# A change to a kernel

A Trainium2 kernel in raw Bass. Each change is traced through the code before it is run; then its result is given, and at the end why.

## The inputs

From the reference program:

~~~python
D_MODEL = 1024
BATCH = 1
SEQ = 512
DEPTH = 2
GRID_W = 64
CTX_LEN = 256
N_MIXERS = 2
N_ATTN_LAYERS = (DEPTH + N_MIXERS - 1) // N_MIXERS
N_RET_LAYERS = DEPTH // N_MIXERS
HEAD_DIM = 64
N_HEADS = D_MODEL // HEAD_DIM
N_KV_HEADS = N_HEADS // 4
GQA_GROUP = N_HEADS // N_KV_HEADS
WINDOW = 128
ATTN_BLOCK = 128
ATTN_PROJ = (N_HEADS + 2 * N_KV_HEADS) * HEAD_DIM
RET_HEADS = D_MODEL // 256
RET_QK_DIM = D_MODEL // RET_HEADS
RET_V_DIM = 2 * D_MODEL // RET_HEADS
RET_VWIDTH = 2 * D_MODEL
RET_CHUNK = 128
RET_PROJ = 2 * D_MODEL + 2 * RET_VWIDTH
D_FF = -(-8 * D_MODEL // (3 * 256)) * 256
ROPE_BASE = 10000.0
EPS = 1e-6
NEG_INF = -1e30
N_GROUPS = 4
GROUP_W = D_MODEL // N_GROUPS
HEADS = 4
HEAD_DIM_2 = GROUP_W // HEADS
CHUNK = 128
DIFF_QK = HEAD_DIM_2 // 2
ROT_HALF = DIFF_QK // 2
ROPE_THETA = 10000.0
Q_BLOCK = 128
D_FF_2 = 2816
G_AU, G_AV, G_BX, G_BB, G_BC, G_CF, G_DQ, G_DK, G_DV = range(9)
IN_COLS = 9 * GROUP_W
KV_COL0 = G_DK * GROUP_W
def setup_inputs(seed=0):
    out = dict(first_inputs(seed))
    for name, value in second_inputs(seed + 1).items():
        if name != "x":
            out[name + "_2"] = value
    return out
def setup_inputs(seed=0):
    import zlib
    import numpy as np
    out = dict(_drawn_inputs(seed))
    spreads = {}
    factors = {'norm1_g': 6.986,
     'norm2_g': 5.839,
     'attn_q_norm': 8.0,
     'attn_k_norm': 8.0,
     'attn_sink': 8.0,
     'ret_gn_g': 8.0,
     'norm1_g_2': 5.331,
     'norm2_g_2': 26.606,
     'gmlp_bs_2': 64.0,
     'lambda_q1_2': 41.89,
     'lambda_k1_2': 5.937,
     'lambda_q2_2': 119.643,
     'lambda_k2_2': 8.0,
     'subln_g_2': 200.0,
     'final_g_2': 23.787,
     'gmlp_ws_2': 2.704}
    for name, (base, spread) in spreads.items():
        noise = np.random.default_rng([zlib.crc32(name.encode()), seed]).standard_normal(out[name].shape)
        drawn = base * np.exp(spread * noise) if base else spread * noise
        out[name] = jnp.asarray(drawn.astype(out[name].dtype))
    for name, factor in factors.items():
        out[name] = (out[name] * factor).astype(out[name].dtype)
    return out
~~~

## The kernel

This version passes the check below. Parts that the changes do not touch are left out, as marked.

~~~python
from contextlib import ExitStack
import concourse.bass as bass
from concourse import mybir
import numpy as np
ALU = mybir.AluOpType
ACT = mybir.ActivationFunctionType
F32 = mybir.dt.float32
F32R = mybir.dt.float32r
BF16 = mybir.dt.bfloat16
AX = mybir.AxisListType.X
P = 128
D = 1024
KT = D // P
S = 512
L = 256
T = S + L
FF = 2816
FT = FF // P
CH = 2
FC = FT // CH
NV = 6 * D // P
NA = 6 * D // 512
# ... lines 23 to 25 left out
DUNIT = FC * P
# ... lines 27 to 31 left out
class Signals:
# ... lines 33 to 40 left out
    def up(self, name, event, by=1):
        h = self.handle(name)
        self.n[name] += by
        self.values[name, event] = self.n[name]
        return h, by
    def __call__(self, name, event):
        v = self.values[name, event] if self.final else self.values.get((name, event), 1)
        return self.handle(name), v
def plan_units():
    units, first = [], {}
    def add(key, tensor, indices, n):
        first[key] = len(units)
        units.extend((tensor, i, n) for i in indices)
    def ffn(l):
        for ch in range(CH):
            add(("up", l, ch), f"win{l}", range(2 * ch * FC, 2 * (ch + 1) * FC), UNIT)
            add(("down", l, ch), f"wdn{l}", range(ch * KT, (ch + 1) * KT), DUNIT)
    add("qkv", "wqkv", range(12), UNIT)
    add(("out", 0), "wo0", range(KT), UNIT)
    ffn(0)
    add("ret", "wret", range(64), UNIT)
    ffn(1)
    for l in (2, 3):
        add(("zin", l), f"zin{l}", range(18), UNIT)
        add(("out", l), f"zout{l}", range(KT), UNIT)
        ffn(l)
    return units, first
class Memory:
    def __init__(self, nc, ctx):
# ... lines 70 to 77 left out
        self.MOD = t("MOD", [P, 4, NV, 2])
# ... lines 79 to 81 left out
        self.ADB = t("ADB", [P, 4, NV])
# ... lines 83 to 87 left out
        self.CW = t("CW", [P, 2, FT, 3])
        self.FG = t("FG", [P, KT])
        self.PS = [ctx.enter_context(nc.psum_tensor(f"PS{b}", [P, 1024], F32)) for b in range(4)]
        self.LT = [self.MOD[:, 3, 4 * i:4 * i + 4, :].rearrange("p a b -> p (a b)") for i in range(4)]
        self.acc, self.tr = self.PS[3][:, 0:512], self.PS[3][:, 512:512 + 2 * NV]
# ... lines 93 to 97 left out
        self.feed_forward()
# ... lines 99 to 105 left out
            n *= s
        out = self.nc.alloc_sbuf_tensor_at(name, shape, dt, offset=self.top)
        self.top += (n + 31) // 32 * 32
        return out
    def first_ada(self):
        t = self.tile
        self.AR0 = [t(f"AR0{i}", [P, 4, 512]) for i in range(2)]
        self.EV0 = t("EV0", [P, 512])
    def feed_forward(self):
        t = self.tile
        self.WK = [t(f"WK{i}", [P, T]) for i in range(3)]
# ... lines 117 to 124 stand in the diff
        self.RI = t("RI", [P, T])
    def attention(self):
        t = self.tile
        kc = L + S + 2 * P
        self.aQ = t("aQ", [P, 8, T])
        self.aK = t("aK", [P, 4, 2, kc], F32R)
        self.aMKB = t("aMKB", [P, 4, 3 * P], BF16)
        self.aV = t("aV", [P, 8, L])
        top = self.top
        self.aRAW = [t(f"aR{i}", [P, T]) for i in range(2)]
        self.aSQ = t("aSQ", [P, T])
# ... lines 136 to 194 left out
        self.top = top
        self.dQS = t("dQS", [P, 2, 2 * P])
        self.dP = [[t(f"dP{m}{i}", [P, T]) for i in range(3 - m)] for m in range(2)]
        self.dPT = [t(f"dPT{i}", [P, 6, P]) for i in range(2)]
        self.OD = t("OD", [P, 2, T])
        self.dNM = t("dNM", [P, 8, 2])
        self.dRL = t("dRL", [P, 8, 2])
def bank(ps, m):
    return ps[m // 2][:, 512 * (m % 2):512 * (m % 2) + 512]
def flat(t, a, b):
# ... lines 205 to 210 stand in the diff
        PE.wait_ge(*on("w_lo", u))
        if after:
            PE.wait_ge(*on(*after))
        hi, lo = src
        for k in range(nk):
            if ready:
                PE.wait_ge(*on(ready[0], (*ready[1:], k)))
            for i, (w, h) in enumerate(((WH, hi), (WH, lo), (WL, hi))):
                for a, b, _ in segs:
                    mm = PE.matmul(dst[:, a:b], w[u % 2][:, k * P:(k + 1) * P], h[:, k, a:b],
                                   start=(k == 0 and i == 0), stop=(k == nk - 1 and i == 2))
        mm.then_inc(*on.up("product", u))
    def product_rows(u, nk, k0, width, tiles, dst, first, last, ready=None):
        PE.wait_ge(*on("w_lo", u))
        for m in tiles:
            for k in range(nk):
                if ready and m == tiles[0]:
# ... lines 228 to 232 left out
    def ada_sum(l, nb, buf, before):
        for half in range(2):
            PE.wait_ge(*on(f"ada_load{half}", (l, nb)))
            if half == 0 and before is not None:
                PE.wait_ge(*on("ada_copied", before))
            for q in range(4):
                mm = PE.matmul(M.acc[32 * q:32 * q + 32, :], M.CAC[:, l // 2, 4 * half + q, :], buf[half][:, q, :],
                               start=(half == 0), stop=(half == 1))
            mm.then_inc(*on.up("ada_sum", (l, nb, half)))
    def ada_turn(l, nb, ev):
        PE.wait_ge(*on("ada_copied", (l, nb)))
        for s in range(4):
            mm = PE.matmul(M.tr[:, nb * 8 + 2 * s:nb * 8 + 2 * s + 2], ev[:, s * P:(s + 1) * P], M.SEL[:, :],
                           start=True, stop=True)
        mm.then_inc(*on.up("ada_turned", (l, nb)))
    def before_part(l, nb):
        return (l, nb - 1) if nb else (l - 1, NA - 1) if l else None
# ... lines 250 to 258 left out
        for k in range(KT):
            PE.wait_ge(*on("squared", (tag, k)))
            for a, b, _ in segs:
                mm = PE.matmul(PS[2][:, a:b], M.ONE[:, :], M.WK[k % 2][:, a:b], start=(k == 0), stop=(k == KT - 1))
            if k < KT - 1:
                mm.then_inc(*on.up("square_taken", (tag, k)))
        mm.then_inc(*on.up("mean_square", tag))
    def project(l, segs):
        u = FIRST["out", l]
        if l == 0:
            PE.wait_ge(*on("o_lo", (5, 1)))
# ... lines 270 to 276 stand in the diff
            up, down = FIRST["up", l, ch], FIRST["down", l, ch]
            for j in range(FC):
                jj = ch * FC + j
                if j:
                    free = (gate, (l, jj - 1)), ("up_taken", (l, jj - 1))
                elif ch:
                    free = ("x_down", (l, 0, KT - 2)), ("x_down", (l, 0, KT - 1))
# ... lines 284 to 295 stand in the diff
                product(down + m, PS[m % 2], (M.DH, M.DL), FC, segs, after, ("d_lo", l, ch) if m == 0 else None)
    def attention():
        u = FIRST["qkv"]
        buf = (flat(M.aV, 0, 8).rearrange("p (a n) -> p a n", a=4), M.aAR)
        for n in range(10):
            half = n % 2
            product(u + n, PS[half], (HH, HL), KT, ALL, ("q_squared", n - 2) if n > 1 else None,
                    ("h_lo", "0a") if n == 0 else None)
            if n < 8:
                ada_sum(0, A0 + n, buf, (0, A0 + n - 1))
            PE.wait_ge(*on("q_squared", n))
# ... lines 307 to 310 left out
            if n < 8:
                ada_turn(0, A0 + n, M.aKF)
        PE.wait_ge(*on("rms", ("q", 9)))
        for half in range(2):
            product_rows(u + 10 + half, 4, 4 * half, L, range(6), lambda m: bank(PS, m)[:, 0:L], half == 0, half == 1)
# ... lines 316 to 318 left out
        for b in range(6):
# ... lines 320 to 322 left out
            for step in range(16 + 4):
# ... lines 324 to 356 left out
                if n >= 0 and n % 2 == 0:
# ... lines 358 to 364 left out
                    for k in range(nk):
                        for g in range(2):
                            v0 = (2 * p + g) * 64
                            mm = PE.matmul(PS[3][64 * g:64 * g + 64, 512 + j * P:512 + (j + 1) * P],
                                           M.aV[:, k if k < 2 else b + k, v0:v0 + 64], M.aPT[t % 2][:, g * nk + k, :],
                                           start=(k == 0), stop=(k == nk - 1))
                    mm.then_inc(*on.up("a_values", (b, t)))
    def retention():
        vb = [bank(PS, m) for m in range(6)]
        PE.wait_ge(*on("table", "retention"))
        for h in range(4):
# ... lines 376 to 417 left out
            for n in range(4):
                half = n % 2
# ... lines 420 to 422 left out
                for v in range(2):
                    for k in range(4):
                        if n == 0 and v == 0:
                            PE.wait_ge(*on("y_lo", (h, k)))
                        for i, (wt, y) in enumerate(((WH, M.rYH), (WH, M.rYL), (WL, M.rYH))):
                            col = (v * 4 + k) * P
                            mm = PE.matmul(PS[half][:, 512 * v:512 * v + 512], wt[half][:, col:col + P], y[:, k, :],
# ... lines 430 to 524 left out
            PE.wait_ge(*on("o_squared", (l, t)))
            PE.wait_ge(*on("d_out", (l, last, 1)))
            PE.wait_ge(*on("d_turned", (l, last, 7)))
            for a, b, _ in segs:
                mm = PE.matmul(PS[2 + t][:, a:b], M.dBD[:, :], (M.dP[0][0], M.dP[0][1])[t][:, a:b], start=True, stop=True)
            mm.then_inc(*on.up("o_square_sum", (l, t)))
    PE.wait_ge(*on("c_ready", 0))
    for nb in range(A0):
        ada_sum(0, nb, M.AR0, before_part(0, nb))
        ada_turn(0, nb, M.EV0)
    mean_square("0a", ALL, False)
# ... lines 536 to 552 stand in the diff
    COPY, SQUARE, IDENT, EXP = ACT.Copy, ACT.Square, ACT.Identity, ACT.Exp
    def refill(u):
        if u >= len(UNITS):
            return
        n = UNITS[u][2]
        AC.wait_ge(*on(f"load{u % 2}", u))
        if u > 1:
            AC.wait_ge(*on("product", u - 2))
        AC.activation(M.WH[u % 2][:, 0:n], M.WR[u % 2][:, 0:n], COPY).then_inc(*on.up("w_hi", u))
    def ada_copy(l, nb, ev):
        AC.wait_ge(*on("ada_sum", (l, nb, 1)))
        if nb:
            AC.wait_ge(*on("ada_turned", (l, nb - 1)))
        AC.activation(ev, M.acc, COPY).then_inc(*on.up("ada_copied", (l, nb)))
    def rsqrt(tag, dst, var, tmp, ready):
        AC.wait_ge(*on(*ready))
        AC.activation(dst, var, ACT.Abs_reciprocal_sqrt, bias=M.EPSC[:, 0:1]).then_inc(*on.up("rsqrt", tag))
        AC.wait_ge(*on("rsqrt", tag))
        AC.activation(tmp, dst, SQUARE, scale=0.5 ** 0.5).then_inc(*on.up("rsqrt_half", tag))
# ... lines 572 to 578 left out
    def norm(tag, l, which, segs):
        n = segs[-1][1]
        rsqrt(tag, M.RI[:, 0:n], PS[2][:, 0:n], M.RS[:, 0:n], ("mean_square", tag))
        for k in range(KT):
# ... lines 583 to 588 left out
            for a, b, j in segs:
                i = AC.activation(HH[:, k, a:b], t[:, a:b], IDENT, bias=MOD[:, l, 24 * which + k, j:j + 1])
            i.then_inc(*on.up("h_hi", (tag, k)))
    def project(l, tag, n):
        u = FIRST["out", l]
        for m in range(KT):
            refill(u + m + 2)
            AC.wait_ge(*on("x_out", (l, m)))
            if m > 1:
                AC.wait_ge(*on("square_summed", (tag, m - 2)))
            square(tag, m, n)
# ... lines 600 to 613 stand in the diff
                if l < 2:
                    AC.activation(SG[:, 0:n], PS[0][:, 0:n], ACT.Silu).then_inc(*on.up("gate_taken", (l, jj)))
                else:
                    AC.activation(SG[:, 0:n], PS[0][:, 0:n], COPY, scale=M.CW[:, l - 2, jj, 1:2]).then_inc(*on.up("conv_mid", (l, jj)))
                    AC.wait_ge(*on("gate_taken_conv", (l, jj)))
                    AC.activation(SG[:, 0:n], SG[:, 0:n], ACT.Silu).then_inc(*on.up("gate_silu", (l, jj)))
                refill(u + 3)
                AC.wait_ge(*on("up_taken", (l, jj)))
                AC.activation(M.DH[:, j, 0:n], HF[:, 0:n], COPY).then_inc(*on.up("d_hi", (l, jj)))
            for m in range(KT):
                refill(down + m + 2)
                if ch == CH - 1 and tag:
                    AC.wait_ge(*on("x_down", (l, ch, m)))
                    if m > 1:
                        AC.wait_ge(*on("square_summed", (tag, m - 2)))
                    square(tag, m, n)
    def attention():
        u = FIRST["qkv"]
        AC.wait_ge(*on("aMKB", 1))
        for n in range(10):
            half, raw = n % 2, M.aRAW[n % 2]
# ... lines 635 to 637 left out
            AC.activation(raw[:, :], PS[half][:, 0:T], COPY).then_inc(*on.up("q_raw", n))
            AC.activation(M.aSQ[:, :], PS[half][:, 0:T], SQUARE).then_inc(*on.up("q_squared", n))
            refill(u + n + 2)
            if n < 8:
                ada_copy(0, A0 + n, M.aKF[:, 0:512])
            rsqrt(("q", n), M.aRI[:, :], PS[2][:, 0:T], M.aSQ[:, :], ("q_square_sum", n))
            AC.wait_ge(*on("q_normed", n))
            if n == 8:
                AC.wait_ge(*on("ada_turned", (0, NA - 1)))
# ... lines 647 to 654 left out
            for g in range(2):
                own, other = slice(64 * g, 64 * g + 64), slice(64 - 64 * g, 128 - 64 * g)
                kg = M.aK[:, 2 * half + g, :, :]
                for i, (a, b, z) in enumerate(((0, L, 0), (L, T, P))):
                    AC.activation(kg[own, 0, a + z:b + z], M.aKF[own, a:b], COPY).then_inc(*on.up("k_hi", (half, g, i)))
                    AC.activation(kg[other, 1, a + z:b + z], M.aKF[own, a:b], COPY).then_inc(*on.up("k_hi2", (half, g, i)))
# ... lines 661 to 665 left out
        def stack(b, step):
            q0 = b * P
            for g in range(2):
                own = slice(64 * g, 64 * g + 64)
                dst = M.aQS[:].rearrange("p (t g) n -> p g t n", g=2)
                AC.activation(dst[own, g], M.aQ[own, :, q0:q0 + P], COPY).then_inc(*on.up("q_hi", (b, g)))
        AC.wait_ge(*on("aV_odd", 5))
        AC.wait_ge(*on("q_t1", 9))
        stack(0, None)
        for b in range(6):
            nk = 5 if b < 4 else 2
            w, nb = nk * P, min(nk, 4)
            for step in range(16 + 4):
                n = step
                if n < 16:
# ... lines 681 to 683 left out
                    AC.activation(M.aP[n % 3][:, 0:w + 1], PS[n % 2][:, 0:w + 1], EXP, bias=M.aNM[:, n:n + 1], scale=0.125,
                                  accum_out=M.aRSM[:, n:n + 1]).then_inc(*on.up("a_exp", (b, n)))
                if step == 15 and b < 5:
                    AC.wait_ge(*on("a_scores", (b, 15)))
                    stack(b + 1, b)
# ... lines 689 to 703 left out
    def retention():
        vb = [bank(PS, m) for m in range(6)]
        for h in range(4):
# ... lines 707 to 712 left out
            for e in range(2):
                refill(u + 6 + e)
                AC.wait_ge(*on("product", u + 4 + e))
                AC.activation(M.rG[:, e, :], PS[e][:, 512:1024], ACT.Silu).then_inc(*on.up("r_gate", (h, e)))
# ... lines 717 to 735 left out
            AC.activation(M.rG[:, 2, :], PS[3][:, 0:512], ACT.Silu).then_inc(*on.up("r_gate", (h, 2)))
# ... lines 737 to 739 left out
            AC.activation(M.rG[:, 3, :], PS[3][:, 512:1024], ACT.Silu).then_inc(*on.up("r_gate", (h, 3)))
# ... lines 741 to 745 left out
    def mixers(l):
# ... lines 747 to 767 left out
        for q, t in enumerate((T1, T2)):
            mm = nt // 2
            AC.activation(t[:, 0:mm * L], flat(M.AV, q * mm, (q + 1) * mm), SQUARE).then_inc(*on.up("av_squared", (l, q)))
# ... lines 771 to 798 left out
        for b in range(3 if n > S else 2):
            nm = 6 if b < 2 else 2
            w = nm * P
            for step in range(8 + 3):
                i = step
                if i < 8:
                    for mp in range(2):
# ... lines 806 to 810 left out
                        AC.activation(M.dP[mp][i % (3 - mp)][:, 0:w], PS[mp][:, 0:w], EXP, bias=M.dNM[:, i, mp:mp + 1],
                                      scale=32 ** -0.5, accum_out=M.dRL[:, i, mp:mp + 1]).then_inc(*on.up("d_exp", (l, b, i, mp)))
# ... lines 813 to 837 left out
    AC.activation(M.CAC[:, :, :, 0:2], M.CIN[:, :, :, :], ACT.Silu).then_inc(*on.up("c_ready", 0))
    AC.wait_ge(*on("step", "abs"))
    AC.activation(M.LT[0], M.LT[1], EXP, scale=-1.0).then_inc(*on.up("decay_exp", 0))
    for nb in range(A0):
        ada_copy(0, nb, M.EV0[:, :])
# ... lines 843 to 851 left out
    feed_forward(0, 1, "1a")
# ... lines 853 to 857 left out
    feed_forward(1, 2, None)
    AC.wait_ge(*on("x_down", (1, CH - 1, KT - 1)))
# ... lines 860 to 862 left out
    for l in (2, 3):
# ... lines 864 to 868 left out
        feed_forward(l, 3 if l == 2 else None, "3a" if l == 2 else "final")
# ... lines 870 to 872 left out
def vector_program(VE, M, on, FIRST, UNITS):
    PS, X, HH, HL, MOD, SCL = M.PS, M.X, M.HH, M.HL, M.MOD, M.SCL
    def refill(u):
        if u >= len(UNITS):
            return
        n = UNITS[u][2]
        VE.wait_ge(*on("w_hi", u))
        VE.tensor_tensor(M.WL[u % 2][:, 0:n], M.WR[u % 2][:, 0:n], M.WH[u % 2][:, 0:n].bitcast(F32),
                         ALU.subtract).then_inc(*on.up("w_lo", u))
    def step(ins, event):
        ins.then_inc(*on.up("step", event))
        VE.wait_ge(*on("step", event))
    def ada_finish(l, part, v0, v1):
        VE.wait_ge(*on("ada_turned", (l, v1 // 4 - 1)))
        tr = M.tr.rearrange("p (v j) -> p v j", j=2)
# ... lines 888 to 899 stand in the diff
        VE.scalar_tensor_tensor(dst, tmp, 1.5, dst, ALU.subtract, ALU.mult, reverse0=True).then_inc(*on.up("rms", tag))
        VE.wait_ge(*on("rms", tag))
    def norm(tag, l, which, segs):
        n = segs[-1][1]
        newton(tag, M.RI[:, 0:n], PS[2][:, 0:n], M.RS[:, 0:n])
        tile = {k: M.TT[(k - (k > 3) - (k > 6)) % 3] for k in range(KT) if k not in (3, 6)}
        def low(k):
            VE.wait_ge(*on("h_hi", (tag, k)))
            if k in (3, 6):
                i = VE.tensor_tensor(HL[:, k, 0:n], M.TT[3 + (k == 6)][:, 0:n], HH[:, k, 0:n].bitcast(F32), ALU.subtract)
            else:
                for a, b, j in segs:
                    i = VE.scalar_tensor_tensor(HL[:, k, a:b], tile[k][:, a:b], MOD[:, l, 24 * which + k, j:j + 1],
                                                HH[:, k, a:b].bitcast(F32), ALU.add, ALU.subtract)
            i.then_inc(*on.up("h_lo", (tag, k)))
        for k in range(KT):
            if k not in (3, 6):
                if k > 3:
                    VE.wait_ge(*on("h_lo", (tag, k - 3)))
                for a, b, j in segs:
                    i = VE.scalar_tensor_tensor(tile[k][:, a:b], X[:, k, a:b], SCL[:, l, which, k, j:j + 1],
# ... lines 921 to 925 left out
    def project(l, segs):
        u = FIRST["out", l]
        for n in range(KT):
            refill(u + n + 2)
            VE.wait_ge(*on("product", u + n))
            for a, b, j in segs:
                i = VE.scalar_tensor_tensor(X[:, n, a:b], PS[n % 2][:, a:b], MOD[:, l, 16 + n, j:j + 1], X[:, n, a:b],
                                            ALU.mult, ALU.add)
            i.then_inc(*on.up("x_out", (l, n)))
    def feed_forward(l, ada):
# ... lines 936 to 941 stand in the diff
                jj, u = ch * FC + j, up + 2 * j
                refill(u + 2)
                if l > 1:
                    cw = M.CW[:, l - 2, jj, :]
                    VE.wait_ge(*on("conv_mid", (l, jj)))
                    for a, b, _ in segs:
                        i = VE.scalar_tensor_tensor(SG[:, a + 1:b], PS[0][:, a:b - 1], cw[:, 0:1], SG[:, a + 1:b], ALU.mult, ALU.add)
                    step(i, ("conv", l, jj))
# ... lines 950 to 955 stand in the diff
                if jj:
                    VE.wait_ge(*on("d_lo", (l, ch, j - 1) if j else (l, ch - 1, FC - 1)))
                VE.tensor_tensor(HF[:, 0:n], SG[:, 0:n], PS[1][:, 0:n], ALU.mult).then_inc(*on.up("up_taken", (l, jj)))
# ... lines 959 to 964 stand in the diff
                for a, b, j in segs:
# ... lines 966 to 973 stand in the diff
        for i in range(2):
            VE.tensor_copy(M.aMKB[:, 2 * i:2 * i + 2, :].rearrange("p b n -> p (b n)"), M.aRAW[i][:, :]).then_inc(*on.up("aMKB", i))
        T1 = M.aSQ[:, 0:S]
        for n in range(10):
            half, raw, gain = n % 2, M.aRAW[n % 2], M.aQG[:, n // 8:n // 8 + 1]
            refill(u + n + 2)
            newton(("q", n), M.aRI[:, :], PS[2][:, 0:T], M.aSQ[:, :])
            VE.wait_ge(*on("q_raw", n))
            VE.scalar_tensor_tensor(raw[:, :], raw[:, :], gain, M.aRI[:, :], ALU.mult, ALU.mult).then_inc(*on.up("q_normed", n))
            VE.wait_ge(*on("q_normed", n))
# ... lines 984 to 986 left out
            if n == 8:
                VE.wait_ge(*on("ada_turned", (0, NA - 1)))
# ... lines 989 to 991 left out
            VE.tensor_tensor(dst, T1, M.aT2[:, :], ALU.add).then_inc(*on.up("rope", n))
            if n == 7:
                ada_finish(0, 2, 4 * A0, NV)
# ... lines 995 to 1000 left out
            for g in range(2):
                own, other = slice(64 * g, 64 * g + 64), slice(64 - 64 * g, 128 - 64 * g)
                kg = M.aK[:, 2 * half + g, :, :]
                for i, (a, b, z) in enumerate(((0, L, 0), (L, T, P))):
                    hi = kg[own, 0, a + z:b + z].bitcast(F32)
                    VE.wait_ge(*on("k_hi", (half, g, i)))
                    VE.tensor_tensor(kg[own, 1, a + z:b + z], M.aKF[own, a:b], hi, ALU.subtract)
                    VE.tensor_tensor(kg[other, 0, a + z:b + z], M.aKF[own, a:b], hi, ALU.subtract).then_inc(*on.up("k_lo", (half, g, i)))
# ... lines 1009 to 1017 left out
        VE.tensor_scalar(M.aSK[:, :], M.aSK[:, :], 8.0 * D, None, ALU.mult).then_inc(*on.up("aSK", 0))
        def stack(b):
            q0 = b * P
            dst = M.aQS[:].rearrange("p (t g) n -> p g t n", g=2)
            for g in range(2):
                own, other = slice(64 * g, 64 * g + 64), slice(64 - 64 * g, 128 - 64 * g)
                VE.wait_ge(*on("q_hi", (b, g)))
                VE.tensor_tensor(dst[other, g], M.aQ[own, :, q0:q0 + P], dst[own, g].bitcast(F32),
                                 ALU.subtract).then_inc(*on.up("q_stacked", (b, g)))
        stack(0)
        for b in range(6):
            nk = 5 if b < 4 else 2
            w = nk * P
            for at in range(16 + 4):
                n = at
# ... lines 1033 to 1036 left out
                if at == 15 and b < 5:
                    stack(b + 1)
                n = at - 1
# ... lines 1040 to 1044 left out
                n = at - 2
# ... lines 1046 to 1051 left out
                n = at - 4
# ... lines 1053 to 1058 left out
    def retention():
# ... lines 1060 to 1063 left out
        def rope(h, what, pa, pb, dst):
# ... lines 1065 to 1070 left out
            VE.tensor_tensor(dst[:, 1, 0:S], T1, T2, ALU.add).then_inc(*on.up("r_rope", e))
        for h in range(4):
# ... lines 1073 to 1084 left out
            for n in range(4):
                refill(u + 8 + n)
                if n == 0:
# ... lines 1088 to 1094 left out
                    step(VE.tensor_tensor(DC, DC, TMP, ALU.add), ("r_decay", h))
# ... lines 1096 to 1098 left out
            for m in range(6):
# ... lines 1100 to 1102 left out
                else:
# ... lines 1104 to 1107 left out
                    step(VE.tensor_tensor(M.rMC[:, :], M.rDC[:, f0:f0 + S], M.rDC[:, b0:b0 + S], ALU.add), ("r_both", h, m))
# ... lines 1109 to 1126 left out
            for n in range(4):
                half = n % 2
                refill(u + 14 + n)
                VE.wait_ge(*on("product", u + 12 + n))
                for v in range(2):
                    f = 2 * n + v
                    i = VE.scalar_tensor_tensor(X[:, f, 0:S], PS[half][:, 512 * v:512 * v + 512], MOD[:, 1, 16 + f, 0:1],
                                                X[:, f, 0:S], ALU.mult, ALU.add)
                i.then_inc(*on.up("r_out", (h, n)))
    def mixers(l):
# ... lines 1137 to 1148 left out
        VE.tensor_scalar(LAM[:, 2:3], LAM[:, 2:3], lam0, -1.0, ALU.add, ALU.mult).then_inc(*on.up("step", ("lambda", l, 2)))
        VE.tensor_scalar(M.SLG[:, :], M.SLG[:, :], 1.0 - lam0, None, ALU.mult).then_inc(*on.up("step", ("subln", l)))
# ... lines 1151 to 1172 left out
        for t in (1, 0):
            tt = (T1, T2)[t]
            VE.wait_ge(*on("mixed", (l, t)))
            VE.tensor_tensor(tt[:, 0:n].rearrange("p (m q) -> p m q", q=P), mixed[t][:, 0:n].rearrange("p (m q) -> p m q", q=P),
                             M.BS[:, t:t + 1, :].to_broadcast([P, nt, P]), ALU.add).then_inc(*on.up("mix_biased", (l, t)))
# ... lines 1178 to 1183 left out
        for v in range(2):
# ... lines 1185 to 1188 left out
            for a, b, _ in segs:
                i = VE.scalar_tensor_tensor(T2[:, a + 1:b], T1[:, a:b - 1], M.SW[:, v, 0:1], T2[:, a + 1:b], ALU.mult, ALU.add)
            step(i, ("sconv", l, v, 0))
            for a, b, _ in segs:
                i = VE.scalar_tensor_tensor(T2[:, a:b - 1], T1[:, a + 1:b], M.SW[:, v, 2:3], T2[:, a:b - 1], ALU.mult, ALU.add)
# ... lines 1194 to 1207 left out
        for b in range(3 if n > S else 2):
# ... lines 1209 to 1214 left out
            for at in range(8 + 1):
                i = at
# ... lines 1217 to 1222 left out
                i = at - 1
                if i >= 0:
# ... lines 1225 to 1229 left out
                    VE.scalar_tensor_tensor(p0[:, 0:w], p1[:, 0:w], sums[:, 1:2], p0[:, 0:w], ALU.mult,
                                            ALU.add).then_inc(*on.up("d_prob", (l, b, i)))
# ... lines 1232 to 1237 left out
    def log_sigmoid():
# ... lines 1239 to 1243 left out
        step(VE.tensor_scalar(s1, z, 2.0, None, ALU.add), "log0")
# ... lines 1245 to 1247 left out
        step(VE.tensor_scalar(series, s2, 1.0 / 17, 1.0 / 15, ALU.mult, ALU.add), "log4")
        for n in (13, 11, 9, 7, 5, 3, 1):
            step(VE.tensor_tensor(series, series, s2, ALU.mult), ("log5", n))
            step(VE.tensor_scalar(series, series, 1.0 / n, None, ALU.add), ("log6", n))
        step(VE.tensor_tensor(series, series, s1, ALU.mult), "log7")
        step(VE.tensor_scalar(LG, LG, 0.0, None, ALU.min), "log8")
        step(VE.scalar_tensor_tensor(LG, series, -2.0, LG, ALU.mult, ALU.add), "log9")
    VE.memset(M.ONE[:, :], 1.0 / D)
# ... lines 1256 to 1259 left out
    ada_finish(0, 1, 0, 4 * A0)
# ... lines 1261 to 1266 left out
    feed_forward(0, 1)
# ... lines 1268 to 1270 left out
    feed_forward(1, 2)
    norm("2a", 2, 0, ALL)
    for l in (2, 3):
# ... lines 1274 to 1276 left out
        feed_forward(l, 3 if l == 2 else None)
# ... lines 1278 to 1283 left out
def pool_program(PO, M, on):
    X, WK = M.X, M.WK
    def squares(tag, n):
        PO.memset(WK[2][:, 0:n], 0.0).then_inc(*on.up("square_summed", (tag, -1)))
        for k in range(KT - 1):
            PO.wait_ge(*on("squared", (tag, k)))
            PO.wait_ge(*on("square_summed", (tag, k - 1)))
            PO.tensor_tensor(WK[2][:, 0:n], WK[2][:, 0:n], WK[k % 2][:, 0:n], ALU.add).then_inc(*on.up("square_summed", (tag, k)))
    def norm(tag, l, which, segs):
        n = segs[-1][1]
        PO.wait_ge(*on("rms", tag))
        for k in (3, 6):
# ... lines 1296 to 1298 left out
            for a, b, j in segs:
                i = PO.tensor_scalar(t[:, a:b], t[:, a:b], M.SCL[:, l, which, k, j:j + 1], M.MOD[:, l, 24 * which + k, j:j + 1],
                                     ALU.mult, ALU.add)
# ... lines 1302 to 1313 left out
    def mixers(l):
        RT = M.mRT
        PO.wait_ge(*on("table", f"mixers{l}"))
        for t in range(4):
# ... lines 1318 to 1322 left out
            PO.tensor_tensor(q, q, RT[:, :], ALU.add).then_inc(*on.up("roped", (l, t)))
# ... lines 1324 to 1328 left out
    PO.wait_ge(*on("d_lo", (0, 1, FC - 1)))
# ... lines 1330 to 1334 left out
    for l in (2, 3):
# ... lines 1336 to 1340 left out
        PO.wait_ge(*on("d_lo", (l, 1, FC - 1)))
# ... lines 1342 to 1344 left out
def sync_program(SP, M, on, FIRST, UNITS, dram, out):
    def load(u):
        if u >= len(UNITS):
            return
        tensor, i, n = UNITS[u]
        if u > 1:
            SP.wait_ge(*on("w_lo", u - 2))
        SP.dma_start(M.WR[u % 2][:, 0:n], dram[tensor][i]).then_inc(*on.up(f"load{u % 2}", u, 16))
    def ada(l, nb, half, buf, after=None):
        if after is not None:
            SP.wait_ge(*on("ada_sum", (*after, half)))
        SP.dma_start(buf[half], dram["ada"][(nb + l * NA) * 2 + half]).then_inc(*on.up(f"ada_load{half}", (l, nb), 16))
# ... lines 1357 to 1377 stand in the diff
            {3: "p a b -> p (a b)", 4: "p a b c -> p (a b c)"}[len(t.shape)])
        SP.dma_start(ap, dram[name]).then_inc(*on.up("small", 0, 16))
    buf = [t[:, :, :] for t in M.AR0]
    for half in range(2):
        ada(0, 0, half, buf)
    SP.dma_start(M.X[:, :, :], dram["xt"].rearrange("p (k t) -> p k t", k=KT)).then_inc(*on.up("x_load", 0, 16))
    for nb in range(1, A0):
        for half in range(2):
            ada(0, nb, half, buf, (0, nb - 1))
    load(0)
    load(1)
    table("attention", ((M.aCOS[:, :], dram["cos64"]), (M.aSIN[:, :], dram["sin64"]), (M.aBD[:, :], dram["bd64"]),
                        (M.aQG[:, :], dram["qkgain"]), (M.aRAW[0][:, :], dram["mask"][:, 0:T]),
                        (M.aRAW[1][:, :], dram["mask"][:, T:2 * T])))
    u = FIRST["qkv"]
    buf = (M.aV[:, :, :].rearrange("p (a b) n -> p a (b n)", b=2), M.aAR[:, :, :])
    for n in range(12):
        if n < 8:
            for half in range(2):
                ada(0, A0 + n, half, buf, (0, A0 + n - 1))
        load(u + n + 2)
    SP.wait_ge(*on("aV_odd", 5))
    SP.wait_ge(*on("aV", 4))
    SP.wait_ge(*on("q_t1", 9))
    for t, name in ((M.aID, "ident"), (M.aSK, "sink")):
        SP.dma_start(t[:, :], dram[name]).then_inc(*on.up("aID", 0, 16))
# ... lines 1404 to 1406 left out
    SP.wait_ge(*on("o_lo", (5, 1)))
    feed_forward(0, 1)
    SP.wait_ge(*on("h_lo", ("1a", KT - 1)))
    table("retention", ((M.rCOS[:, :], dram["cos256"]), (M.rSIN[:, :], dram["sin256"]), (M.rGG[:, :], dram["gngain"])))
    u = FIRST["ret"]
    for h in range(4):
        if h:
            SP.wait_ge(*on("r_out", (h - 1, 3)))
        SP.dma_start(M.rDS, dram["dist"]).then_inc(*on.up("r_dist_load", h, 16))
        for n in range(16):
            load(u + 16 * h + n + 2)
    SP.wait_ge(*on("r_out", (3, 3)))
    feed_forward(1, 2)
    SP.wait_ge(*on("x_down", (1, CH - 1, KT - 1)))
    SP.dma_start(M.X[:, :, S:T], dram["xc2"].rearrange("p (k t) -> p k t", k=KT)).then_inc(*on.up("x_load", 1, 16))
    for l in (2, 3):
        SP.wait_ge(*on("h_lo", (f"{l}a", KT - 1)))
        table(f"mixers{l}", ((M.dBD[:, :], dram["bd64"]), (M.SLG[:, :], dram["subln"][l - 2]), (M.LQ[:, :, :], dram["lambda"][l - 2]),
                             (M.WS[:, :, :], dram["gmlp_w"][l - 2]), (M.BS[:, :, :], dram["gmlp_b"][l - 2]),
                             (M.mCOS[:, :], dram["cos32"]), (M.mSIN[:, :], dram["sin32"]), (M.CS[:, :], dram["dft64"]),
                             (M.dID[:, :], dram["ident"]), (M.SW[:, :, :], dram["sconv"][l - 2])))
        SP.dma_start(M.CN[:, :, :, :], dram["dft512"]).then_inc(*on.up("dft", (l, 0), 16))
# ... lines 1429 to 1431 left out
        if l == 2:
            SP.wait_ge(*on("dft_tokens", (l, 0, 1)))
            SP.dma_start(M.CN[:, :, 0, :], dram["dft256"]).then_inc(*on.up("dft", (l, 1), 16))
# ... lines 1435 to 1437 left out
        if l == 2:
            SP.wait_ge(*on("mix_lo", (l, 7)))
        feed_forward(l, 3 if l == 2 else None)
    for k in range(KT):
        SP.wait_ge(*on("final", k))
        SP.dma_start(out[k], M.X[:, k, 0:S]).then_inc(*on.up("stored", k, 16))
    SP.wait_ge(*on("stored", KT - 1))
def rotary(dim, feature):
    f = np.float32
    half = dim // 4
# ... lines 1448 to 1450 left out
    ang = pos * inv[feature % half][:, None]
    sign = np.where(feature % (dim // 2) < half, -1.0, 1.0).astype(f)[:, None]
    return np.cos(ang).astype(f), (np.sin(ang) * sign).astype(f)
def layout(x):
    f = np.float32
    a = {k: np.asarray(v) for k, v in x.items()}
    def cols(v):
        v = v.reshape(*v.shape[:-1], -1, P)
# ... lines 1459 to 1461 left out
    d["xt"] = xt.reshape(KT, P, T).transpose(1, 0, 2).reshape(P, KT * T)
    cin = np.stack([np.stack([a["c"][0], a["c_ctx"]], 0), np.stack([a["c_2"][0], a["c_ctx_2"]], 0)], 0)
    d["cin"] = cin.reshape(2, 2, KT, P).transpose(3, 0, 2, 1).reshape(P, -1)
    adb = np.concatenate([a["ada_b"], a["b_ada_2"]], 0)
    d["adb"] = adb.reshape(4, NV, P).transpose(2, 0, 1).reshape(P, -1)
    g = np.stack([np.concatenate([a["norm1_g"], a["norm1_g_2"]], 0), np.concatenate([a["norm2_g"], a["norm2_g_2"]], 0)], 1)
    d["gn"] = g.reshape(4, 2, KT, P).transpose(3, 0, 1, 2).reshape(P, -1)
    sel = np.zeros((P, 2), f)
    for q in range(4):
        for j in range(2):
# ... lines 1472 to 1478 stand in the diff
    w = a["attn_w_qkv"][0]
    heads = [h for p in range(2) for j in range(4) for h in ((2 * p) * 4 + j, (2 * p + 1) * 4 + j)]
    order = np.concatenate([np.arange(h * 64, h * 64 + 64) for h in heads])
    wv = w[:, 1280:].reshape(2, 4, P, L).transpose(0, 2, 1, 3).reshape(2, P, UNIT)
    d["wqkv"] = np.concatenate([units(w[:, order], KT), units(w[:, 1024:1280], KT), wv], 0)
    d["wo0"] = units(a["attn_w_o"][0][order], KT)
    d["sink"] = a["attn_sink"][0][heads].reshape(1, 16)
    d["qkgain"] = np.stack([np.tile(a["attn_q_norm"][0], 2), np.tile(a["attn_k_norm"][0], 2)], 1)
    d["bd64"] = np.kron(np.eye(2, dtype=f), np.full((64, 64), 1 / 64, f))
    d["ident"] = np.eye(P, dtype=f)
    d["cos64"], d["sin64"] = rotary(64, np.arange(P) % 64)
# ... lines 1490 to 1494 left out
    d["mask"] = np.stack(mask, 1).reshape(P, -1).astype(f)
# ... lines 1496 to 1498 left out
    for h in range(4):
        parts.append(units(w[:, 256 * h + pair], KT))
        parts.append(units(w[:, D + 256 * h + pair], KT))
        parts.append(units(w[:, 4 * D + 512 * h:4 * D + 512 * h + 256], KT))
        parts.append(w[:, 2 * D + 512 * h:2 * D + 512 * (h + 1)].reshape(4, 2, P, 512).transpose(0, 2, 1, 3).reshape(4, P, UNIT))
        parts.append(units(w[:, 4 * D + 512 * h + 256:4 * D + 512 * (h + 1)], KT))
        u = wo[512 * h:512 * (h + 1)].reshape(4, P, 4, 2, P).transpose(2, 1, 3, 0, 4)
        parts.append(u.reshape(4, P, UNIT))
    wi = units(a["ffn_w_in"][1], KT)
    d["wret"] = np.concatenate(parts + [wi[0:1], wi[FT:FT + 1]], 0)
# ... lines 1509 to 1511 left out
    d["gngain"] = a["ret_gn_g"][0].reshape(16, P).T
    d["decay"] = np.broadcast_to(a["ret_decay_logit"][0].reshape(8), (P, 8))
    d["dist"] = (np.arange(-(S + P), L + S)[None, :] - np.arange(P)[:, None]).astype(f)
    d["xc2"] = a["ctx_2"][0].T.reshape(KT, P, L).transpose(1, 0, 2).reshape(P, KT * L)
    rows = lambda w: w.reshape(2, 4, P, L).transpose(0, 2, 1, 3).reshape(2, P, UNIT)
# ... lines 1517 to 1523 left out
    d["gmlp_b"] = np.repeat(a["gmlp_bs_2"].reshape(2, 2, 2, P).transpose(0, 2, 1, 3), 64, axis=1)
    d["sconv"] = a["sconv_w_2"].reshape(2, 3, 2, P).transpose(0, 3, 2, 1)
    d["ffnconv"] = a["ffn_conv_w_2"].reshape(2, 3, FT, P).transpose(3, 0, 2, 1)
    lam = np.stack([a["lambda_q1_2"], a["lambda_q2_2"], a["lambda_k1_2"], a["lambda_k2_2"]], 1)
    d["lambda"] = np.broadcast_to(lam[:, None], (2, P, 4, 32))
    d["subln"] = np.tile(a["subln_g_2"], (1, 2)).reshape(2, P, 1)
    d["finalg"] = a["final_g_2"].reshape(KT, P).T
# ... lines 1531 to 1535 left out
    for n in (S, L):
        cs = np.stack([dft(n, np.cos), -dft(n, np.sin)], 0)
        cs = cs.reshape(2, n // P, P, n).transpose(2, 0, 1, 3)
        d[f"dft{n}"] = (cs if n == S else cs.reshape(P, 2, 2 * L)).astype(f)
    for l in range(4):
        wi = (a["ffn_w_in"] if l < 2 else a["ffn_w_up_2"])[l % 2]
        u = units(wi, KT)
        d[f"win{l}"] = np.stack([u[:FT], u[FT:]], 1).reshape(2 * FT, P, UNIT)
        wd = (a["ffn_w_out"] if l < 2 else a["ffn_w_down_2"])[l % 2]
        d[f"wdn{l}"] = np.concatenate([units(wd[c * FC * P:(c + 1) * FC * P], FC) for c in range(CH)], 0)
    return {k: np.ascontiguousarray(v, dtype=v.dtype) for k, v in d.items()}
def program(shapes, nc_of):
    values = {}
    for final in (False, True):
        nc = nc_of()
        dram = {k: nc.dram_tensor(f"in_{k}", s, F32, kind="ExternalInput").ap() for k, s in shapes.items()}
        out = nc.dram_tensor("out_x", (KT, P, S), F32, kind="ExternalOutput").ap()
        units, first = plan_units()
        with ExitStack() as ctx:
# ... lines 1555 to 1560 left out
            sync_program(nc.sync, M, on, first, units, dram, out)
    return nc
def kernel(**inputs):
# ... lines 1564 to 1570 left out
    return np.ascontiguousarray(got.reshape(D, S).T.reshape(1, S, D))
~~~

## The check

Each version is built for the chip and then run in the instruction-level simulator with its race detector on. The run must end, and the outputs must be finite and agree with the reference within bounds. A version can fail by a data race, a semaphore race, a deadlock, NaN or inf, wrong values, a read of memory that it has not written, or a refusal by the build. The simulator fills memory that was never written with NaN and refuses most reads of bytes that still belong to an earlier tile. The race detector takes semaphore waits and drains, with what follows from them, as order. Queue order serves between TensorE's matmuls and transposes, except in the row-tile case below; on another engine it does not order a compute instruction's write after an earlier compute instruction's read, whatever the distance. It also counts as data races, when nothing orders them, two engines on one PSUM bank and 32-partition quadrant, reads included; two matmuls from different row tiles of one tiling mode into one bank and quadrant; and two Pool instructions in which different Q7 cores both read or both write the same 16 partitions, the cores being counted from each operand's start partition. A wait on an engine's compute instruction covers its earlier compute instructions. Most reads of SBUF or PSUM bytes last written under another tensor's name are refused, padding included.

## Change 1, to the kernel above

~~~diff
--- before.py
+++ after.py
@@ -117,8 +117,8 @@
         top = self.top
         self.DH = t("DH", [P, FC, T], F32R)
         self.DL = t("DL", [P, FC, T], F32R)
-        self.AR = [t(f"AR{i}", [P, 4, 512]) for i in range(2)]
-        self.EV = t("EV", [P, 512])
+        self.AT = [t(f"AT{i}", [P, D]) for i in range(3)]
+        self.CB = t("CB", [P, 2, D])
         self.top = top
         self.TT = [t(f"TT{i}", [P, T]) for i in range(5)]
         self.RS = t("RS", [P, T])
@@ -205,6 +205,19 @@
     return t[:, a:b, :].rearrange("p a b -> p (a b)")
 def segments(l):
     return ALL if l in (0, 2) else IMG
+def ada_columns(l, v):
+    return (0, 1) if l in (0, 2) or v < 2 * KT else (0,)
+def ada_slots():
+    at, v = {}, 0
+    for ch in range(CH):
+        for j in range(FC):
+            at["up", ch, j] = (v, v + 1)
+            v += 2
+        if ch == 0:
+            for m in range(NV - 2 * FT):
+                at["down", ch, m] = (v,)
+                v += 1
+    return at
 def tensor_program(PE, M, on, FIRST):
     PS, HH, HL, WH, WL = M.PS, M.HH, M.HL, M.WH, M.WL
     def product(u, dst, src, nk, segs, after=None, ready=None):
@@ -270,7 +283,7 @@
         for n in range(KT):
             product(u + n, PS[n % 2], (HH, HL), KT, segs, ("x_out", (l, n - 2)) if n > 1 else None,
                     ("mix_lo", l) if l and n == 0 else None)
-    def feed_forward(l, ada):
+    def feed_forward(l):
         segs = segments(l)
         gate = "gate_taken" if l < 2 else "gate_taken_conv"
         for ch in range(CH):
@@ -284,12 +297,7 @@
                 else:
                     free = None, None
                 product(up + 2 * j, PS[0], (HH, HL), KT, segs, free[0], ("h_lo", f"{l}b") if jj == 0 else None)
-                part = j if ch == 0 else FC if j == FC - 1 else None
-                if ada is not None and part is not None:
-                    ada_sum(ada, part, M.AR, before_part(ada, part))
                 product(up + 2 * j + 1, PS[1], (HH, HL), KT, segs, free[1])
-                if ada is not None and part is not None:
-                    ada_turn(ada, part, M.EV)
             PE.wait_ge(*on(gate, (l, (ch + 1) * FC - 1)))
             for m in range(KT):
                 after = ("x_down", (l, ch, m - 2)) if m > 1 else ("up_taken", (l, (ch + 1) * FC - 1))
@@ -536,17 +544,17 @@
     attention()
     project(0, ALL)
     mean_square("0b", ALL, True)
-    feed_forward(0, 1)
+    feed_forward(0)
     mean_square("1a", ALL, True)
     retention()
     mean_square("1b", IMG, False)
-    feed_forward(1, 2)
+    feed_forward(1)
     mean_square("2a", ALL, False)
     for l in (2, 3):
         mixers(l)
         project(l, segments(l))
         mean_square(f"{l}b", segments(l), True)
-        feed_forward(l, 3 if l == 2 else None)
+        feed_forward(l)
         mean_square("3a" if l == 2 else "final", segments(l), True)
 def scalar_program(AC, M, on, FIRST, UNITS):
     PS, X, HH, MOD = M.PS, M.X, M.HH, M.MOD
@@ -600,14 +608,14 @@
     def feed_forward(l, ada, tag):
         n = segments(l)[-1][1]
         SG, HF = M.WK[0], M.WK[1]
+        if ada is not None:
+            AC.wait_ge(*on("cb_load", ada))
+            AC.activation(M.CB[:, :, :], M.CB[:, :, :], ACT.Silu).then_inc(*on.up("cb", ada))
         for ch in range(CH):
             up, down = FIRST["up", l, ch], FIRST["down", l, ch]
             for j in range(FC):
                 jj, u = ch * FC + j, up + 2 * j
                 refill(u + 2)
-                part = j if ch == 0 else FC if j == FC - 1 else None
-                if ada is not None and part is not None:
-                    ada_copy(ada, part, M.EV[:, :])
                 AC.wait_ge(*on("product", u))
                 if jj:
                     AC.wait_ge(*on("up_taken", (l, jj - 1)))
@@ -888,12 +896,30 @@
         for j in range(2):
             i = VE.tensor_tensor(MOD[:, l, v0:v1, j], tr[:, v0:v1, j], M.ADB[:, l, v0:v1], ALU.add)
         step(i, ("mod", l, part))
+        scales(l, part, v0, v1)
+    def scales(l, part, v0, v1):
         for which in range(2):
             if v0 <= 24 * which + 8 and 24 * which + 16 <= v1:
-                for j in range(2):
+                for j in ada_columns(l, 24 * which + 8):
                     i = VE.scalar_tensor_tensor(SCL[:, l, which, :, j], MOD[:, l, 24 * which + 8:24 * which + 16, j], 1.0,
                                                 M.GN[:, l, which, :], ALU.add, ALU.mult)
         step(i, ("scl", l, part))
+    def ada_tiles(l, tiles):
+        for v in tiles:
+            VE.wait_ge(*on(f"mod_load{v % 3}", (l, v)))
+            if v:
+                VE.wait_ge(*on("ada_taken", (l, v - 1)))
+            for j in ada_columns(l, v):
+                i = VE.scalar_tensor_tensor((PS[3], M.AT[v % 3])[j][:, :], M.AT[v % 3][:, :], 1.0, M.CB[:, j, :],
+                                            ALU.mult, ALU.mult, accum_out=MOD[:, l, v, j:j + 1])
+            i.then_inc(*on.up("ada_taken", (l, v)))
+    def ada_bias(l):
+        VE.wait_ge(*on("ada_taken", (l, NV - 1)))
+        for j in range(2):
+            n = NV if j in ada_columns(l, NV - 1) else 2 * KT
+            i = VE.tensor_tensor(MOD[:, l, 0:n, j], MOD[:, l, 0:n, j], M.ADB[:, l, 0:n], ALU.add)
+        step(i, ("mod", l, 0))
+        scales(l, 0, 0, NV)
     def newton(tag, dst, var, tmp):
         VE.wait_ge(*on("rsqrt_half", tag))
         step(VE.scalar_tensor_tensor(tmp, var, EPS, tmp, ALU.add, ALU.mult), ("newton", tag))
@@ -936,6 +962,9 @@
         segs = segments(l)
         n = segs[-1][1]
         SG, HF = M.WK[0], M.WK[1]
+        slots = ada_slots()
+        if ada is not None:
+            VE.wait_ge(*on("cb", ada))
         for ch in range(CH):
             up, down = FIRST["up", l, ch], FIRST["down", l, ch]
             for j in range(FC):
@@ -950,6 +979,8 @@
                     for a, b, _ in segs:
                         i = VE.scalar_tensor_tensor(SG[:, a:b - 1], PS[0][:, a + 1:b], cw[:, 2:3], SG[:, a:b - 1], ALU.mult, ALU.add)
                     i.then_inc(*on.up("gate_taken_conv", (l, jj)))
+                if ada is not None:
+                    ada_tiles(ada, slots["up", ch, j][:1])
                 refill(u + 3)
                 VE.wait_ge(*on("product", u + 1))
                 VE.wait_ge(*on("gate_silu" if l > 1 else "gate_taken", (l, jj)))
@@ -959,6 +990,8 @@
                 VE.wait_ge(*on("d_hi", (l, jj)))
                 VE.tensor_tensor(M.DL[:, j, 0:n], HF[:, 0:n], M.DH[:, j, 0:n].bitcast(F32),
                                  ALU.subtract).then_inc(*on.up("d_lo", (l, ch, j)))
+                if ada is not None:
+                    ada_tiles(ada, slots["up", ch, j][1:])
             for m in range(KT):
                 refill(down + m + 2)
                 VE.wait_ge(*on("product", down + m))
@@ -966,8 +999,10 @@
                     i = VE.scalar_tensor_tensor(X[:, m, a:b], PS[m % 2][:, a:b], MOD[:, l, 40 + m, j:j + 1], X[:, m, a:b],
                                                 ALU.mult, ALU.add)
                 i.then_inc(*on.up("x_down", (l, ch, m)))
-        if ada is not None:
-            ada_finish(ada, 2, 0, NV)
+                if ada is not None:
+                    ada_tiles(ada, slots.get(("down", ch, m), ()))
+                if ada is not None and ch == CH - 1 and m == 0:
+                    ada_bias(ada)
     def attention():
         u = FIRST["qkv"]
         VE.wait_ge(*on("table", "attention"))
@@ -1357,21 +1392,28 @@
     def table(name, loads):
         for t, src in loads:
             SP.dma_start(t, src).then_inc(*on.up("table", name, 16))
+    def ada_tiles(l, tiles):
+        for v in tiles:
+            if v > 2:
+                SP.wait_ge(*on("ada_taken", (l, v - 3)))
+            SP.dma_start(M.AT[v % 3][:, :], dram["adat"][l - 1, v]).then_inc(*on.up(f"mod_load{v % 3}", (l, v), 16))
     def feed_forward(l, ada_l):
-        buf = [t[:, :, :] for t in M.AR]
+        slots = ada_slots()
         if ada_l is not None:
-            for half in range(2):
-                ada(ada_l, 0, half, buf, (ada_l - 1, NA - 1))
+            SP.dma_start(flat(M.CB, 0, 2), dram["cb"][min(ada_l // 2, 1)]).then_inc(*on.up("cb_load", ada_l, 16))
+            ada_tiles(ada_l, range(3))
         for ch in range(CH):
             up, down = FIRST["up", l, ch], FIRST["down", l, ch]
             for j in range(FC):
+                mine = [v + 3 for v in slots["up", ch, j] if v + 3 < NV] if ada_l is not None else []
                 load(up + 2 * j + 2)
                 load(up + 2 * j + 3)
-                if ada_l is not None and ch == 0:
-                    for half in range(2):
-                        ada(ada_l, j + 1, half, buf, (ada_l, j))
+                if ada_l is not None:
+                    ada_tiles(ada_l, mine)
             for m in range(KT):
                 load(down + m + 2)
+                if ada_l is not None:
+                    ada_tiles(ada_l, [v + 3 for v in slots.get(("down", ch, m), ()) if v + 3 < NV])
     SP.dma_start(M.CW[:, :, :, :], dram["ffnconv"]).then_inc(*on.up("small", 0, 16))
     for t, name in ((M.CIN, "cin"), (M.ADB, "adb"), (M.GN, "gn"), (M.SEL, "sel"), (M.LG, "decay"), (M.FG, "finalg")):
         ap = t[:, :] if len(t.shape) == 2 else t[:].rearrange(
@@ -1472,7 +1514,10 @@
             sel[32 * q + j, j] = 1
     d["sel"] = sel
     w = np.concatenate([a["ada_w"], a["w_ada_2"]], 0)
-    d["ada"] = w.reshape(4, 2, 4, P, 12, 512).transpose(0, 4, 1, 3, 2, 5).reshape(96, P, 4, 512)
+    d["ada"] = w[0].reshape(2, 4, P, 12, 512).transpose(3, 0, 2, 1, 4).reshape(24, P, 4, 512)
+    d["adat"] = w[1:].transpose(0, 2, 1).reshape(3, NV, P, D)
+    cb = np.stack([np.stack([a["c"][0], a["c_ctx"]], 0), np.stack([a["c_2"][0], a["c_ctx_2"]], 0)], 0)
+    d["cb"] = np.broadcast_to(cb.reshape(2, 1, 2 * D), (2, P, 2 * D))
     def units(w, kt):
         n = w.shape[1] // P
         return w.reshape(kt, P, n, P).transpose(2, 1, 0, 3).reshape(n, P, kt * P)
~~~

### Trace

1. The diff, hunk by hunk.
 - Memory: `AR`, `EV` become `AT` (three [128,1024] F32) and `CB` ([128,2,1024] F32) behind `DH`, `DL`.
 - New helpers `ada_columns` and `ada_slots` (48 tiles over up and down steps).
 - Tensor: `ada_sum`/`ada_turn` leave `feed_forward`; callers lose the argument.
 - Scalar: `ada_copy` leaves; a Silu in place on `CB`, wait `cb_load`, increment `cb`.
 - Vector: `scales` split out; new `ada_tiles` (reads `AT`, `CB`; writes `PS[3]`, `AT`, `MOD`; increments `ada_taken`), `ada_bias`, and their call sites.
 - Sync: loads of `CB` and `AT` with `cb_load`, `mod_load0..2`.
 - Host layout: `ada` for layer 0 only, new `adat` and `cb`.

2. Space. `AR`+`EV` took 2·8192+2048 = 18432 bytes a partition; `AT`+`CB` take 3·4096+8192 = 20480. Growth is 2048 bytes. Part of the allocator's lines are left out, so no total can be formed. `TT`, `RS`, `RI` need 7·3072 = 21504 bytes and overlay `DH` alone (11·768·4 = 33792), so they do not reach `AT`.

3. Slot count. ch 0 up takes v = 0..21, down takes `NV - 2 * FT` = 48-44 = 4 tiles, 22..25, and ch 1 up takes 26..47. That makes exactly 48. `ada_bias` runs at ch 1, m = 0, after tile 47, and waits `ada_taken` for NV-1. Complete.

4. Host data. `w[1:].transpose(0, 2, 1).reshape(3, NV, P, D)` puts output column v·128+p at partition p of tile v, the place where `MOD[:, l, v, j]` expects it. The old transpose (0,4,1,3,2,5) without its first dim is (3,0,2,1,4), as written. `min(ada_l // 2, 1)` gives 0,1,1 for layers 1,2,3, the same as `l // 2`. The dot product over D of a weight row with silu(c) is the right sum.

5. Unwritten columns? For l = 1 and 3, j = 1 is written only for v < 16. `ada_bias` takes n = 2·KT = 16 there, and `scales` uses `ada_columns(l, 32)` = (0,) for the second norm. Readers of j = 1 in layers 1 and 3 are the first norm (shift 0..7, scale 8..15), since `segments(1)` and `segments(3)` are IMG afterwards. No unwritten modulation is read on the printed lines.

6. `CB` order. Sync loads with `cb_load`, Scalar waits it, rewrites `CB` in place and increments `cb`; Vector waits `cb` before its first tile. The load follows `o_lo` (5,1), `r_out` (3,3) or `mix_lo` (2,7), at the end of the attention, retention or mixer phase. The removed Sync wait was on `ada_sum` of the previous layer, which is an earlier event than these, so its removal loses no order visible here.

7. `PS[3]`. The PE ada matmuls into `acc` and `tr` are gone from `feed_forward`, whose products use `PS[0]` and `PS[1]`, with `mean_square` on `PS[2]`. Vector is alone on both banks of `PS[3]`. Later PE writes in the next mixer come after `h_lo` of the next norm, issued and completed after `ada_bias`. An fp32 Vector write to PSUM is allowed by the Trainium skill's PSUM page, and both tensor inputs are in SBUF starting at partition 0, so the two-quadrant hang does not arise.

8. Sync against Vector: a cycle? At ch 0, j = 0, Sync issues load(up+2) and load(up+3), then waits `ada_taken` 0 and 1 for tiles 3 and 4. Vector reaches those with refills u+2 and u+3 only, both already loaded. At j = 5, tile 10 came from slot 7 (j = 3). At the last, tile 47 came from slot 44 (ch 1, j = 9). In the down loop, tile 22+m was requested at slot 19+m. No cycle.

9. `mod_load` semaphores. Each tile v+3 is issued only after `ada_taken` v, which follows Vector's wait on `mod_load{v % 3}`. Thus one load is in flight per semaphore, and no partial count of 16 can be met by another DMA.

10. Vector's own order inside `ada_tiles`. With l = 1, v = 0 in `feed_forward(0, 1)`, `ada_columns(1, 0)` is (0, 1), so two instructions go out:
 - j = 0: out `PS[3]`, reads `M.AT[0]` and `M.CB[:, 0, :]`, accumulates to `MOD[:, 1, 0, 0:1]`.
 - j = 1: out `M.AT[0]`, reads `M.AT[0]` and `M.CB[:, 1, :]`, accumulates to `MOD[:, 1, 0, 1:2]`.
 Question: does anything hold j = 1's write to `AT[0]` behind j = 0's read of it? The only `then_inc` is after the loop, `i.then_inc(*on.up("ada_taken", (l, v)))`, on the j = 1 instruction. The waits `mod_load0` and, for v > 0, `ada_taken` v-1 both come before j = 0. Between the two instructions there is neither a wait nor a drain. The check states that on an engine other than TensorE, queue order does not order a write after an earlier read, whatever the distance.
 
11. Could the chip's own pipeline close it? The Vector page describes a DRAIN after every op, but says it is a start-to-start gap and not a data-visibility fence, and that a next op which is not held starts earlier. Both instructions start at quadrant 0. The detector counts only semaphore waits and drains and what follows from them; a pipeline flush supplies no such edge. The in-place overlap within j = 1 alone is one instruction and is harmless; the cross-instruction read of j = 0 is the hazard. Surrounding printed code shows the opposite habit: `conv` on `SG` passes through `step(...)` before `SG` is written again.

12. Extent of the hazard. It recurs for l = 1 and 3 at v = 0..15 and for l = 2 at all 48 tiles. For v ≥ 16 in layers 1 and 3 only `PS[3]` is written, and `ada_taken` v-1 orders the successive writes. The reload of `AT[v % 3]` waits `ada_taken` v, which covers both instructions, so that edge is sound.

13. Remaining places. `ada_bias` adds j = 0 and j = 1 on disjoint strided columns; `step` on the last covers both before `scales` reads `MOD`. `MOD[:, 3, 0:16]` aliases `LT`, but layer 3's tiles start in `feed_forward(2, 3)`, after retention. Acceptance of `accum_out` on `scalar_tensor_tensor`, and its reducing operation, rest on the builder; the Trainium skill does not state them.

14. Weighing. The unordered write of `AT[v % 3]` after the j = 0 read is present on every schedule and is met at the first tile of `feed_forward(0, 1)`. Values would probably be right, since the engine issues in order, but the race detector is expected to report it first. A refusal of the accumulator form by the build is the only earlier candidate, and it has no printed support. The forecast is a data race.

Verdict before the run: it fails with a data race (chance of passing: 10 in 100).

### Result

The version passed the check. It also gave the right result on a Trainium2 chip.

## Why change 1 passed

A near version failed with a data race:

~~~text
RaceCondition: Single-core race (core 0)
WRITE(PS3) without proper synchronization with prior op WRITE(PS3) which is DVE instruction #690, but this WRITE is only synchronized with DVE instructions through #688.
Prior Instruction I-23954 : DVE TensorScalarPtr wait:S[ada_load0]>=208 out=[dt.float32@PS3_set:[[1024, 128], [1, 1024]], dt.float32@MOD_58_set+96:[[384, 128], [1, 1]]] in=[dt.float32@AT0_104_set:[[1024, 128], [1, 1024]], 1, dt.float32@CB_107_set:[[2048, 128], [1, 1024]]] op0=AluOpType.mult reverse0=False op1=AluOpType.mult reverse1=False apply_transpose=False is_tensor_scalar_addr=False is_scalar_tensor_tensor=True is_tensor_tensor_scan=False negate_second_output=False 
[cut]
~~~

From that version to this one:

~~~diff
--- before.py
+++ after.py
@@ -907,8 +907,10 @@
     def ada_tiles(l, tiles):
         for v in tiles:
-            VE.wait_ge(*on(f"ada_load{v % 3}", (l, v)))
+            VE.wait_ge(*on(f"mod_load{v % 3}", (l, v)))
+            if v:
+                VE.wait_ge(*on("ada_taken", (l, v - 1)))
             for j in ada_columns(l, v):
-                i = VE.scalar_tensor_tensor(PS[3][:, :], M.AT[v % 3][:, :], 1.0, M.CB[:, j, :], ALU.mult, ALU.mult,
-                                            accum_out=MOD[:, l, v, j:j + 1])
+                i = VE.scalar_tensor_tensor((PS[3], M.AT[v % 3])[j][:, :], M.AT[v % 3][:, :], 1.0, M.CB[:, j, :],
+                                            ALU.mult, ALU.mult, accum_out=MOD[:, l, v, j:j + 1])
             i.then_inc(*on.up("ada_taken", (l, v)))
     def ada_bias(l):
@@ -1395,5 +1397,5 @@
             if v > 2:
                 SP.wait_ge(*on("ada_taken", (l, v - 3)))
-            SP.dma_start(M.AT[v % 3][:, :], dram["adat"][l - 1, v]).then_inc(*on.up(f"ada_load{v % 3}", (l, v), 16))
+            SP.dma_start(M.AT[v % 3][:, :], dram["adat"][l - 1, v]).then_inc(*on.up(f"mod_load{v % 3}", (l, v), 16))
     def feed_forward(l, ada_l):
         slots = ada_slots()
~~~

The weak place is `PS[3]`, a scratch output with no reader: each tile's product goes there only so that `accum_out` can be taken. In the near version both columns wrote it. The message names the prior write: `MOD` at offset 96 is layer 1, tile 0, j = 0 (48·2 columns per layer), with `AT0` and the first half of `CB`. The other write is cut off, likely j = 1 of that tile. The rule, from the message, is that a second write of the same bytes on the Vector queue needs synchronization.

`(PS[3], M.AT[v % 3])[j][:, :]` leaves one `PS[3]` write per tile. The wait on `ada_taken` for v - 1 orders it after the previous tile's, because `then_inc` sits on the tile's last instruction and a wait covers the earlier ones.

What remains is j = 1 writing `AT` after j = 0 read it, with no wait between. The stated check calls that unordered, yet the run reported nothing; stated rule and result disagree. Likely the detector set j = 1 against its own read of the same bytes; no message shows this. On the chip, likely j = 1 overwrites each element only after its own read, behind j = 0's in a strict FIFO. The chip result was right.

The trace in hindsight. Steps 10 and 11 went wrong, and steps 12 and 14 built on them. The question "does anything hold j = 1's write to `AT[0]` behind j = 0's read of it?" was answered by the check's sentence alone, and the report was taken as nearly certain, with 10 in 100 left for a pass. That no wait stands there is true. That the detector must report this pair was assumed.

The printed line shows what sets the pair apart: j = 1 has `M.AT[v % 3]` both as output and as first input, over the same [128,1024] elements. Step 11 called that in-place overlap harmless but did not connect it with j = 0's read, which goes through the same queue first. This was ground for doubt about both the report and any harm, though not proof of a pass.

Step 11's appeal to `step(...)` in `conv` is also weak: there `SG` is read and added to again, so the wait guards a read after a write. Step 12's remark that `ada_taken` orders successive `PS[3]` writes, made there only for v ≥ 16 in layers 1 and 3, holds between all tiles of a layer and is half of the closure; the other half is that j = 1 no longer writes `PS[3]`.

To carry over. When a Vector reduction gains a throwaway output, list every pair of writes to that scratch, inside a loop trip and across trips, and find the wait for each. Where a later instruction overwrites in place what an earlier one on the same queue read, keep the forecast well short of certain.
